# A change to a kernel

A Trainium2 kernel in Tile. Each change is traced through the code before it is run; then its result is given, and at the end why.

## The inputs

From the reference program:

~~~python
D_MODEL = 1024
BATCH = 1
SEQ = 256
DEPTH = 2
W_LRU = D_MODEL // 2
LRU_BLOCKS = 8
LRU_C = 8.0
CONV_K = 4
SSM_HEAD_DIM = 64
SSM_D_INNER = D_MODEL
SSM_HEADS = SSM_D_INNER // SSM_HEAD_DIM
SSM_GROUPS = 2
SSM_STATE = 128
SSM_CHUNK = 128
SSM_CONV_CH = SSM_D_INNER + 2 * SSM_GROUPS * SSM_STATE
ATTN_HEAD_DIM = 64
ATTN_Q_HEADS = (D_MODEL // 2) // ATTN_HEAD_DIM
ATTN_KV_HEADS = 2
WINDOW = 128
ATTN_BLOCK = WINDOW
MIX_WIDTH = W_LRU + SSM_D_INNER + ATTN_Q_HEADS * ATTN_HEAD_DIM
_SEG = (W_LRU, W_LRU,
        SSM_D_INNER, SSM_CONV_CH, SSM_HEADS,
        ATTN_Q_HEADS * ATTN_HEAD_DIM,
        ATTN_KV_HEADS * ATTN_HEAD_DIM,
        ATTN_KV_HEADS * ATTN_HEAD_DIM)
IN_COLS = sum(_SEG)
SPLIT_POINTS = tuple(int(v) for v in np.cumsum(_SEG)[:-1])
PEER_HEADS = 8
PEER_NKEYS = 128
PEER_EXPERTS = PEER_NKEYS * PEER_NKEYS
PEER_DKEY = 128
PEER_TOPK = 16
PEER_CHUNK = 128
DN_ALPHA = (2 * DEPTH) ** 0.25
DN_BETA = (8 * DEPTH) ** -0.25
LN_EPS = 1e-5
~~~

The reference program's inputs, by name, type and shape:

~~~text
x: float32 [1, 256, 1024]
emb_ln_g: float32 [1024]
emb_ln_b: float32 [1024]
w_in: float32 [2, 1024, 4368]
rg_conv_w: float32 [2, 4, 512]
rg_conv_b: float32 [2, 512]
rg_wa: float32 [2, 8, 64, 64]
rg_ba: float32 [2, 512]
rg_wx: float32 [2, 8, 64, 64]
rg_bx: float32 [2, 512]
rg_lambda: float32 [2, 512]
ssm_conv_w: float32 [2, 4, 1536]
ssm_conv_b: float32 [2, 1536]
ssm_dt_bias: float32 [2, 16]
ssm_a_log: float32 [2, 16]
ssm_d: float32 [2, 16]
ssm_norm_g: float32 [2, 1024]
attn_sinks: float32 [2, 8]
w_out: float32 [2, 2048, 1024]
ln1_g: float32 [2, 1024]
ln1_b: float32 [2, 1024]
peer_wq: float32 [2, 1024, 1024]
peer_keys: float32 [2, 2, 128, 64]
peer_u: float32 [2, 16384, 1024]
peer_v: float32 [2, 16384, 1024]
ln2_g: float32 [2, 1024]
ln2_b: float32 [2, 1024]
~~~

## The kernel

This version passes the check below. Parts that the changes do not touch are left out, as marked.

~~~python
from contextlib import ExitStack
import concourse.bass as bass
import concourse.tile as tile
from concourse import mybir
from concourse._compat import with_exitstack
F32 = mybir.dt.float32
F32R = mybir.dt.float32r
BF16 = mybir.dt.bfloat16
F16 = mybir.dt.float16
U32 = mybir.dt.uint32
AF = mybir.ActivationFunctionType
OP = mybir.AluOpType
AX = mybir.AxisListType
D = 1024
SEQ = 256
DEPTH = 2
KD = D // 128
EPS = 1e-5
ALPHA = float((2 * DEPTH) ** 0.25)
NEG = -1e30
N_XBC, N_Z, N_RGX, N_RGG, N_QKV = 12, 8, 4, 4, 6
N_IN = 1 + N_XBC + N_Z + N_RGX + N_RGG + N_QKV
N_OUT = 16
N_WQ = 8
N_W = N_IN + N_OUT + N_WQ
_PP = {}
# ... lines 27 to 31 left out
PPW = _off
_RB = {"dtb": (0, 16), "alog": (16, 16), "dsk": (32, 16), "sink": (48, 8)}
RBW = 56
R_RAW = 4
LOOK = 2
HEAD = 3
GS = float(2 ** 15)
PACE = 1.4
@with_exitstack
def trunk(ctx, tc, x, wst, ut, vr, pp_d, rb_d, lnrow, bd_d, keys_d, out):
    nc = tc.nc
    PE, ACT, DVE, POOL, SP = nc.tensor, nc.scalar, nc.vector, nc.gpsimd, nc.sync
    const = ctx.enter_context(tc.tile_pool(name="const", bufs=1))
    hpool = ctx.enter_context(tc.tile_pool(name="hpool", bufs=1))
    stream = ctx.enter_context(tc.tile_pool(name="stream", bufs=1))
    psum = ctx.enter_context(tc.tile_pool(name="psum", bufs=1, space=bass.MemoryType.PSUM))
    dram = ctx.enter_context(tc.tile_pool(name="dram", bufs=1, space=bass.MemoryType.DRAM))
    items = []
    index = {}
    def item(key, ap, kind="w"):
        index[key] = len(items)
        items.append((ap, kind))
    h_dram = []
    for l in range(DEPTH):
        hd = dram.tile([2, 128, D], F32, name=f"hd{l}")
        h_dram.append(hd)
    def row(i):
        return bass.AP(tensor=lnrow.tensor, offset=lnrow.offset + i * D, ap=[[0, 128], [1, D]])
    for l in range(DEPTH):
        for i in range(N_IN + N_OUT):
            item(("w", l, i), wst[l, i])
        item(("g1", l), row(2 + 4 * l), "r")
        item(("b1", l), row(3 + 4 * l), "r")
        for i in range(N_IN + N_OUT, N_W):
            item(("w", l, i), wst[l, i])
        for j in range(128):
            item(("u", l, j), ut[l, j])
        for j in range(128):
            item(("v", l, j), vr[l, :, j])
        for tb in range(2):
            item(("h", l, tb), h_dram[l][tb], "r")
        item(("g2", l), row(4 + 4 * l), "r")
        item(("b2", l), row(5 + 4 * l), "r")
    on_pool = set()
    for l in range(DEPTH):
        on_pool.update(index["w", l, i] for i in (0, 1, 14, 16, 18, N_IN + N_OUT, N_IN + N_OUT + 1))
        on_pool.update(index["u", l, j] for j in range(2, 52) if j % 3)
    st = dict(nd=0, ns=0)
    raws, splits, done = {}, {}, set()
    def pump_dma():
        first = 0
        while st["nd"] < len(items):
            n = st["nd"]
            if n - R_RAW >= 0 and (n - R_RAW) not in done:
                return
            raw = stream.tile([128, D], F32, name="raw", bufs=R_RAW)
            SP.dma_start(out=raw, in_=items[n][0])
            raws[n] = raw
            st["nd"] += 1
    def pump_split(upto):
        while st["ns"] <= min(upto, len(items) - 1):
            n = st["ns"]
            if items[n][1] == "w":
                pump_dma()
                if n not in raws:
                    return
                raw = raws.pop(n)
                hi = stream.tile([128, D], F32R, name="hi", bufs=LOOK + 1)
                lo = stream.tile([128, D], F32R, name="lo", bufs=LOOK + 1)
                ACT.activation(hi, raw, AF.Copy)
                (POOL if n in on_pool else DVE).tensor_tensor(lo, raw, hi.bitcast(F32), op=OP.subtract)
                splits[n] = (hi, lo)
                done.add(n)
                pump_dma()
            st["ns"] += 1
    def weights(key, ahead=True):
        n = index[key]
        pump_split(n)
        if ahead:
            pump_split(n + LOOK)
        return splits.pop(n)
    def rawtile(key):
        n = index[key]
        pump_dma()
        return raws[n]
    def rawdone(key):
        n = index[key]
        raws.pop(n)
        done.add(n)
        pump_dma()
    mixp = tc.tile_pool(name="mix0", bufs=1)
    mix = mixp.__enter__()
    jp = mix.tile([128, 128], F32, name="jp")
    POOL.iota(jp, pattern=[[1, 128]], base=0, channel_multiplier=-1, allow_small_or_imprecise_dtypes=True)
    ident = const.tile([128, 128], F32, name="ident")
    POOL.tensor_scalar(ident, jp, 0.0, None, op0=OP.is_equal)
    iota2 = const.tile([128, 128, 2], F16, name="iota2")
    iota16 = const.tile([128, 16, 16], BF16, name="iota16")
    identb = const.tile([128, 128], BF16, name="identb")
    tri_le = const.tile([128, 128], F32, name="tri_le")
    tri_gt = const.tile([128, 128], F32, name="tri_gt")
    tri_gr = const.tile([128, 128], F32R, name="tri_gr")
    mask0 = const.tile([128, 4, 128], BF16, name="mask0")
    mask1 = const.tile([128, 2, 2, 128], BF16, name="mask1")
    pp = const.tile([128, DEPTH, PPW], F32, name="pp")
    rb = const.tile([128, DEPTH, RBW], F32, name="rb")
    kbd = const.tile([128, DEPTH, 128], F32, name="kbd")
    def P(name, l, i, n=1):
        o, _ = _PP[name]
        return pp[:, l, o + i:o + i + n]
    def RB(name, l):
        o, w = _RB[name]
        return rb[:, l, o:o + w]
    def make_consts():
        POOL.iota(iota2, pattern=[[1, 128], [0, 2]], base=0, channel_multiplier=0, allow_small_or_imprecise_dtypes=True)
        POOL.iota(iota16, pattern=[[1, 16], [0, 16]], base=0, channel_multiplier=0, allow_small_or_imprecise_dtypes=True)
        POOL.tensor_scalar(identb, jp, 0.0, None, op0=OP.is_equal)
        POOL.tensor_scalar(tri_le, jp, 0.0, None, op0=OP.is_ge)
        POOL.tensor_scalar(tri_gt, jp, 0.0, None, op0=OP.is_lt)
        POOL.tensor_scalar(tri_gr, jp, 0.0, None, op0=OP.is_lt)
        for i in range(4):
            POOL.tensor_scalar(mask0[:, i, :], jp, 0.0, NEG, op0=OP.is_gt, op1=OP.mult)
        for i in range(2):
            POOL.tensor_scalar(mask1[:, i, 0, :], jp, 0.0, NEG, op0=OP.is_le, op1=OP.mult)
            POOL.tensor_scalar(mask1[:, i, 1, :], jp, 0.0, NEG, op0=OP.is_gt, op1=OP.mult)
    def load_params():
        POOL.dma_start(out=pp, in_=pp_d.rearrange("l p w -> p l w"))
        POOL.dma_start(out=rb, in_=bass.AP(tensor=rb_d.tensor, offset=rb_d.offset,
                                           ap=[[0, 128], [RBW, DEPTH], [1, RBW]]))
        for i in range(2):
            SP.dma_start(out=kbd[i * 64:(i + 1) * 64, :, :], in_=keys_d[:, i].rearrange("l d k -> d l k"))
    def mm(ps, lhsT, rhs, start, stop):
        PE.matmul(ps, lhsT, rhs, start=start, stop=stop)
    def bank(shape, name="w"):
        return psum.tile(shape, F32, name="w", bufs=4)
    def acc_bank():
        return psum.tile([128, 512], F32, name="acc", bufs=4)
    def layer_norm(h, pool, pre, gb, store, nxt=None, final=False, after=None, unit=1.0):
        ring = isinstance(gb[0], tuple)
        g, b = (rawtile(k) for k in gb) if ring else gb
        with tc.high_priority():
            hT = layer_norm_(h, pool, pre, g, b, store, nxt and index[nxt], final, after, unit)
        for k in gb if ring else ():
            rawdone(k)
        return hT
    warm = const.tile([128, 2], F32, name="warm")
    def load_sqrt(src):
        ACT.activation(warm[:, 1:2], src.bitcast(F32), AF.Sqrt, scale=0.0)
    def layer_norm_(h, pool, pre, g, b, store, nxt, final, after, unit):
        hT = None
        if not final:
            hTh = hpool.tile([128, KD, SEQ], F32R, name="hTh")
            hTl = hpool.tile([128, KD, SEQ], F32R, name="hTl")
            hT = (hTh, hTl)
        xg = pool.tile([128, 2, D], F32, name="sz")
        sq = pool.tile([128, 2, D], F32, name="xdt")
        sm = pool.tile([128, 2, 2], F32, name="ln_sm")
        mv = pool.tile([128, 2, 2], F32, name="ln_mv")
        nw = pool.tile([128, 2, 4], F32, name="ln_nw")
        stats = pool.tile([128, 2, 2, 6], F32, name="ln_st") if pre is None else None
        half = [slice(0, 512), slice(512, 1024)]
        pss = {}
        def n4(tb):
            return (nw[:, tb, i:i + 1] for i in range(4))
        def r(tb, c):
            if pre is None:
                DVE.bn_stats(stats[:, tb, c, :], h[:, tb, half[c]])
            else:
                pre(tb, c, sm[:, tb, c:c + 1])
        def mean(tb):
            if pre is None:
                DVE.bn_aggr(mv[:, tb, :], stats[:, tb].rearrange("p c s -> p (c s)"))
            else:
                DVE.tensor_scalar(mv[:, tb, 0:1], sm[:, tb, 0:1], sm[:, tb, 1:2], -1.0 / D, op0=OP.add, op1=OP.mult)
                ACT.activation(sq[:, tb, :], h[:, tb, :], AF.Square, bias=mv[:, tb, 0:1], accum_out=mv[:, tb, 1:2])
        def var(tb):
            v, s, y, t = n4(tb)
            if pre is None:
                DVE.tensor_scalar(v, mv[:, tb, 1:2], EPS, None, op0=OP.add)
            else:
                DVE.tensor_scalar(v, mv[:, tb, 1:2], 1.0 / (D * unit * unit), EPS, op0=OP.mult, op1=OP.add)
            ACT.activation(s, v, AF.Sqrt)
        def s1(tb, c):
            DVE.scalar_tensor_tensor(xg[:, tb, half[c]], h[:, tb, half[c]], mv[:, tb, 0:1], g[:, half[c]],
                                     op0=OP.subtract if pre is None else OP.add, op1=OP.mult)
        def nr(tb, i):
            v, s, y, t = n4(tb)
            if i == 0:
                DVE.reciprocal(y, s)
            elif i == 1:
                DVE.scalar_tensor_tensor(t, y, v, y, op0=OP.mult, op1=OP.mult)
            elif i == 2:
                DVE.tensor_scalar(t, t, -0.5 / unit, 1.5 / unit, op0=OP.mult, op1=OP.add)
            else:
                DVE.tensor_tensor(y, y, t, op=OP.mult)
        def s2(tb, c):
            v, s, y, t = n4(tb)
            DVE.scalar_tensor_tensor(h[:, tb, half[c]], xg[:, tb, half[c]], y, b[:, half[c]], op0=OP.mult, op1=OP.add)
            if final:
                SP.dma_start(out=store[tb][:, half[c]], in_=h[:, tb, half[c]])
                return
            ps = bank([128, 4, 128])
            for i in range(4):
                k = c * 4 + i
                PE.transpose(ps[:, i, :], h[:, tb, k * 128:(k + 1) * 128], ident)
            pss[tb, c] = ps
            ACT.activation(hTh[:, c * 4:c * 4 + 4, tb * 128:(tb + 1) * 128], ps, AF.Copy)
        def lo(tb, c):
            if not final:
                o = (slice(None), slice(c * 4, c * 4 + 4), slice(tb * 128, (tb + 1) * 128))
                DVE.tensor_tensor(hTl[o], pss[tb, c], hTh[o].bitcast(F32), op=OP.subtract)
        def p(i):
            if not final:
                pump_split(nxt + i)
        order = LN_ORDER[0 if pre is None else 2 if final else 1]
        with tc.manual_schedule(engines={DVE.engine, ACT.engine}):
            for f, *a in order:
                dict(r=r, m=mean, v=var, s=s1, n=nr, o=s2, l=lo, p=p)[f](*a)
            if after:
                after()
        if store is not None and not final:
            for tb in range(2):
                SP.dma_start(out=store[tb], in_=h[:, tb, :])
        return hT
    def seq(t):
        return [(w[0],) + tuple(int(ch) for ch in w[1:]) for w in t.split()]
    LN_ORDER = (
        seq("r00 r01 m0 v0 s00 s01 n00 r10 n01 r11 n02 m1 n03 v1 o00 o01 s10 n10 s11 n11 l00 n12 p1 n13 o10 o11 l01 l10 l11 p2"),
        seq("r00 r01 m0 s00 s01 v0 r10 n00 r11 n01 m1 n02 n03 o00 v1 o01 s10 n10 s11 n11 n12 n13 p1 o10 o11 l00 l01 l10 l11 p2"),
        seq("r00 r01 m0 s00 s01 v0 n00 n01 n02 r10 n03 r11 m1 s10 s11 v1 o00 n10 o01 n11 n12 n13 o10 o11"))
    class Background:
        def __init__(self):
            self.q = []
        def add(self, g):
            self.q.append(g)
        def step(self, n=1):
            while n and self.q:
                try:
                    next(self.q[0])
                    n -= 1
                except StopIteration:
                    self.q.pop(0)
        def drain(self):
            while self.q:
                self.step(1)
    def proj_T(w, hT, ps, first=False):
        hi, lo = w
        hTh, hTl = hT
        if first:
            for n, (a, b) in enumerate(((hi, hTh), (lo, hTh), (hi, hTl))):
                for k in range(KD):
                    mm(ps, a[:, k * 128:(k + 1) * 128], b[:, k, :], n == 0 and k == 0, n == 2 and k == KD - 1)
            return
        for k in range(KD):
            s = slice(k * 128, (k + 1) * 128)
            mm(ps, hi[:, s], hTh[:, k, :], k == 0, False)
            mm(ps, hi[:, s], hTl[:, k, :], False, False)
            mm(ps, lo[:, s], hTh[:, k, :], False, k == KD - 1)
    def newton_rsqrt(pool, v, n):
        s = pool.tile([128, n], F32, name="rs_s")
        y = pool.tile([128, n], F32, name="rs_y")
        ACT.activation(s, v, AF.Sqrt)
        DVE.reciprocal(y, s)
        DVE.tensor_tensor(s, y, y, op=OP.mult)
        DVE.tensor_tensor(s, s, v, op=OP.mult)
        DVE.tensor_scalar(s, s, -0.5, 1.5, op0=OP.mult, op1=OP.add)
        DVE.tensor_tensor(y, y, s, op=OP.mult)
        return y
    def log1p_exp_neg_abs(pool, o, xin, n, tag):
        a = pool.tile([128, n], F32, name=tag + "_a")
        e = pool.tile([128, n], F32, name=tag + "_e")
        q = pool.tile([128, n], F32, name=tag + "_q")
# ... lines 304 to 315 left out
    def layer_consts(l, mix):
        av = mix.tile([128, 16], F32, name="av")
        sp4 = mix.tile([128, 4], F32, name="sp4")
        sp8 = mix.tile([128, 4], F32, name="sp8")
        sp2 = mix.tile([128, 4], F32, name="sp2")
        hba = mix.tile([128, 8], F32, name="hba")
        lamn = mix.tile([128, 4], F32, name="lamn")
# ... lines 323 to 329 left out
    def mixer(l, mix, h, hT, pre):
        hTh, hTl = hT
        bg, bg2 = Background(), Background()
        yTh = mix.tile([128, 16, SEQ], F32R, name="yTh")
        yTl = mix.tile([128, 16, SEQ], F32R, name="yTl")
        xs = mix.tile([128, N_XBC, SEQ], F32, name="xs")
        dt = mix.tile([128, 2, 16], F32, name="dt")
        da = mix.tile([128, 2, 16], F32, name="da")
        das = mix.tile([128, 2, 2, 16], F32R, name="das")
        av, sp2, sp4, hba = pre if pre else layer_consts(l, mix)
        bda = mix.tile([128, 2, 4, 128], F32, name="bda")
        DVE.memset(bda, 0.0)
        for i in range(2):
            for hf in range(2):
                (POOL if l else SP).dma_start(out=bda[hf * 64:(hf + 1) * 64, i, :, hf * 64:(hf + 1) * 64],
                               in_=bd_d[l, i, hf].rearrange("b c d -> c b d"))
        odec = mix.tile([128, 2, 16], F32, name="odec")
        def dt_task(ps):
            dtT = mix.tile([16, SEQ], F32, name="dtT")
            ACT.activation(dtT, ps[0:16, :], AF.Copy)
            pd = bank([128, 2, 16])
            for tb in range(2):
                PE.transpose(pd[:, tb, :], dtT[:, tb * 128:(tb + 1) * 128], ident[0:16, 0:16])
            yield
            DVE.tensor_tensor(dt, pd, RB("dtb", l)[:, None, :].to_broadcast([128, 2, 16]), op=OP.add)
            dr = mix.tile([128, 2, 16], F32, name="dt_raw")
# ... lines 356 to 363 left out
        def conv(o, xp, w0, bias=None):
            if bias is None:
                DVE.tensor_scalar(o, xp[:, 0:SEQ], w0(0), None, op0=OP.mult)
            else:
                DVE.tensor_scalar(o, xp[:, 0:SEQ], w0(0), bias, op0=OP.mult, op1=OP.add)
            for i in range(1, 4):
                DVE.scalar_tensor_tensor(o, xp[:, i:i + SEQ], w0(i), o, op0=OP.mult, op1=OP.add)
        pads = []
        for i in range(4):
            xp_ = mix.tile([128, SEQ + 4], F32, name=f"xp{i}")
            POOL.memset(xp_[:, 0:4], 0.0)
            pads.append(xp_[:, 1:SEQ + 4])
        def ssm_conv(blk, xp):
            conv(xs[:, blk, :], xp, lambda i: P("scw", l, blk * 4 + i))
            ACT.activation(xs[:, blk, :], xs[:, blk, :], AF.Silu, bias=P("scb", l, blk))
            yield
        y = mix.tile([128, 2, D], F32, name="y")
        xdt = mix.tile([128, 2, D], F32, name="xdt")
        cbm = mix.tile([128, 2, 2, 128], F32, name="cbm")
        bnat = mix.tile([128, 2, 128], F32, name="bnat")
        sz = mix.tile([128, 2, D], F32, name="sz")
        hd = lambda ap: ap.rearrange("p (h d) -> p h d", d=64)
        bc = lambda ap, n: ap[:, :, None].to_broadcast([128, n, 64])
        def ssm_core():
            pb = bank([128, 2, 128])
            for g in range(2):
                PE.transpose(pb[:, g, :], xs[:, 8 + g, 0:128], ident)
            pc = bank([128, 2, 2, 128])
            for c in range(2):
                ts = slice(c * 128, (c + 1) * 128)
                for g in range(2):
                    mm(pc[:, c, g, :], xs[:, 8 + g, ts], xs[:, 10 + g, ts], True, True)
            yield
            ACT.activation(bnat, pb, AF.Copy)
# ... lines 398 to 403 left out
            for i in range(5):
                if i < 4:
                    c, q = units[i]
                    pt = bank([128, 4, 128])
                    for b in range(4):
                        PE.transpose(pt[:, b, :], xs[:, q * 4 + b, c * 128:(c + 1) * 128], ident)
                    pts[i] = pt
                if i == 4:
                    pe_ = bank([128, 2, 16])
                    mm(pe_[:, 0, :], tri_gt, da[:, 0, :], True, True)
                    mm(pe_[:, 1, :], tri_le, da[:, 1, :], True, True)
                    ACT.activation(odec, pe_, AF.Exp)
                yield
# ... lines 417 to 426 left out
            for g in range(2):
                cs = slice(g * 512, (g + 1) * 512)
                ps = bank([128, 512])
                mm(ps, bnat[:, g, :], xdd[:, cs], True, True)
                yield
                ACT.activation(sts[:, cs], ps, AF.Copy)
            for g in range(2):
                cs = slice(g * 512, (g + 1) * 512)
                ps = bank([128, 512])
                mm(ps, xs[:, 10 + g, 128:256], sts[:, cs], True, True)
                yield
                tmp = mix.tile([128, 512], F32, name="yoff")
# ... lines 439 to 441 left out
            def seg(c, q):
                srs = []
                for i in range(2):
                    sr = mix.tile([128, 4, 128], F32R, name="sr", bufs=2)
                    DVE.tensor_tensor(sr, tri_le[:, None, :].to_broadcast([128, 4, 128]),
                                      das[:, i, c, q * 4:q * 4 + 4, None].bitcast(F32).to_broadcast([128, 4, 128]),
                                      op=OP.mult)
                    srs.append(sr)
                return srs
            def dec(sr):
                ps = bank([128, 512])
                for i in range(2):
                    mm(ps, tri_gr, sr[i].rearrange("p a b -> p (a b)"), i == 0, i == 1)
                e = mix.tile([128, 4, 128], F32, name="dece", bufs=2)
                ACT.activation(e.rearrange("p a b -> p (a b)"), ps, AF.Exp)
                return e
# ... lines 458 to 481 left out
        def ssm_final():
            ss = mix.tile([128, 4], F32, name="ss")
            for tb in range(2):
                DVE.tensor_tensor(y[:, tb, :], y[:, tb, :], sz[:, tb, :], op=OP.mult)
                yield
                for g in range(2):
                    cs = slice(g * 512, (g + 1) * 512)
                    ACT.activation(sz[:, tb, cs], y[:, tb, cs], AF.Square,
                                   accum_out=ss[:, tb * 2 + g:tb * 2 + g + 1])
            yield
            DVE.tensor_scalar(ss, ss, 1.0 / 512.0, EPS, op0=OP.mult, op1=OP.add)
            r = newton_rsqrt(mix, ss, 4)
            yield
            for tb in range(2):
                for g in range(2):
                    cs = slice(g * 512, (g + 1) * 512)
                    DVE.tensor_scalar(y[:, tb, cs], y[:, tb, cs], r[:, tb * 2 + g:tb * 2 + g + 1], None, op0=OP.mult)
                yield
            for bp in range(4):
                ps = bank([128, 2, 2, 128])
                for i in range(2):
                    b = bp * 2 + i
                    for tb in range(2):
                        PE.transpose(ps[:, i, tb, :], y[:, tb, b * 128:(b + 1) * 128], ident)
                yield
                for i in range(2):
                    b = bp * 2 + i
                    src = ps[:, i].rearrange("p a b -> p (a b)")
                    ACT.activation(yTh[:, 8 + b, :], src, AF.Copy, scale=P("ng", l, b))
                    DVE.scalar_tensor_tensor(yTl[:, 8 + b, :], src, P("ng", l, b), yTh[:, 8 + b, :].bitcast(F32),
                                             op0=OP.mult, op1=OP.subtract)
                yield
        xc = mix.tile([128, 4, SEQ], F32, name="xc")
        gg = mix.tile([128, 4, SEQ], F32, name="gg")
        rr = mix.tile([128, 4, SEQ], F32, name="rr")
        ii = mix.tile([128, 4, SEQ], F32, name="ii")
        aa = mix.tile([128, 4, SEQ], F32, name="aa")
        def rg_conv(blk, xp):
            conv(xc[:, blk, :], xp, lambda i: P("rgw", l, blk * 4 + i), P("rgb", l, blk))
            yield
        def rg_core():
            ACT.activation(gg.rearrange("p a b -> p (a b)"), gg.rearrange("p a b -> p (a b)"), AF.Gelu_apprx_tanh)
            for blk in range(4):
                ps = bank([128, 2, SEQ])
                mm(ps[:, 0, :], bda[:, 0, blk, :], xc[:, blk, :], True, True)
                mm(ps[:, 1, :], bda[:, 1, blk, :], xc[:, blk, :], True, True)
                yield
                ACT.activation(rr[:, blk, :], ps[:, 0, :], AF.Tanh, bias=hba[:, blk:blk + 1], scale=0.5)
# ... lines 530 to 535 left out
            for hf in range(2):
                s2 = slice(hf * 2, hf * 2 + 2)
                xc_, ii_, rr_, aa_, gg_ = (t[:, s2].rearrange("p a b -> p (a b)") for t in (xc, ii, rr, aa, gg))
                DVE.scalar_tensor_tensor(rr_, aa_, 1.0, rr_, op0=OP.add, op1=OP.mult)
                DVE.scalar_tensor_tensor(ii_, ii_, 1.0, xc_, op0=OP.add, op1=OP.mult)
# ... lines 541 to 546 left out
            for hf in range(2):
                s2 = slice(hf * 2, hf * 2 + 2)
                xc_, ii_, rr_, aa_, gg_ = (t[:, s2].rearrange("p a b -> p (a b)") for t in (xc, ii, rr, aa, gg))
                DVE.tensor_tensor(ii_, ii_, xc_, op=OP.mult)
                for blk in (hf * 2, hf * 2 + 1):
                    DVE.tensor_tensor_scan(rr[:, blk, :], aa[:, blk, :], ii[:, blk, :], 0.0, op0=OP.mult, op1=OP.add)
                yield
                DVE.tensor_tensor(rr_, rr_, gg_, op=OP.mult)
                ACT.activation(yTh[:, s2, :], rr[:, s2, :], AF.Copy)
                DVE.tensor_tensor(yTl[:, s2, :], rr[:, s2, :], yTh[:, s2, :].bitcast(F32), op=OP.subtract)
                yield
        qT = mix.tile([128, 4, SEQ], F32, name="qT")
        kT = mix.tile([128, SEQ], F32, name="kT")
        vT = mix.tile([128, SEQ], F32, name="vT")
        vn = mix.tile([128, 2, 128], F32, name="vn")
        def attn():
            pv = bank([128, 2, 128])
            for i in range(2):
                PE.transpose(pv[:, i, :], vT[:, i * 128:(i + 1) * 128], ident)
# ... lines 566 to 568 left out
            small = mix.tile([128, 4, 2, 8], F32, name="at_small")
# ... lines 570 to 572 left out
            def shape(n):
                return 4 // (n + 1), 128 * (n + 1)
            def heads(ap, n, s_):
                per, _ = shape(n)
                return ap.rearrange("p (v h) -> p v h", v=2)[:, :, s_ * per:(s_ + 1) * per]
            def stage_a(n, s_):
                qs = slice(n * 128, (n + 1) * 128)
                per, w = shape(n)
                msk = mask0.rearrange("p a b -> p (a b)") if n == 0 else mask1.rearrange("p a b c -> p (a b c)")
                pss = [bank([128, per, w]) for _ in range(2)]
                with tc.manual_schedule(engines={PE.engine}):
                    for ps in pss:
                        mm(ps.rearrange("p a b -> p (a b)"), identb, msk, True, False)
                    for i in range(per):
                        for kv in range(2):
                            hs = slice(kv * 64, (kv + 1) * 64)
                            mm(pss[kv][:, i, :], qT[hs, s_ * per + i, qs], kT[hs, 0:w], False, i == per - 1)
                state[n, s_] = pss
            def stage_b(n, s_):
                per, w = shape(n)
                pr = mix.tile([128, 2, 512], F32, name="probs", bufs=2)
# ... lines 594 to 607 left out
            def stage_c(n, s_):
                pr = state[n, s_]
                per, w = shape(n)
                r = heads(rs[:, n, :], n, s_)
                DVE.tensor_tensor(r, r, heads(es[:, n, :], n, s_), op=OP.add)
                DVE.reciprocal(r, r)
                prf = pr.rearrange("p v (h w) -> p v h w", w=w)
                DVE.tensor_tensor(prf, prf, r[:, :, :, None].to_broadcast([128, 2, per, w]), op=OP.mult)
            def stage_d(n, s_):
                pr = state[n, s_]
                pTs = []
                for x in range(2):
                    pt = bank([128, 4, 128])
                    for i in range(4):
                        src = pr[:, x, i * 128:(i + 1) * 128] if n == 0 else \
                            pr[:, i // 2, (i % 2) * 256 + x * 128:(i % 2) * 256 + x * 128 + 128]
                        PE.transpose(pt[:, i, :], src, ident)
                    pT = mix.tile([128, 512], F32, name="pT", bufs=2)
# ... lines 626 to 628 left out
            def stage_e(n, s_):
                qs = slice(n * 128, (n + 1) * 128)
                per, w = shape(n)
                pTs = state.pop((n, s_))
                po = bank([128, per, 128])
                with tc.manual_schedule(engines={PE.engine}):
                    for kk in range(n + 1):
                        for kv in range(2):
                            hs = slice(kv * 64, (kv + 1) * 64)
                            src = pTs[kv] if n == 0 else pTs[kk][:, kv * 256:(kv + 1) * 256]
                            mm(po[hs].rearrange("p a b -> p (a b)"), vn[:, kk, hs], src, kk == 0, kk == n)
                ys = slice(4 + s_ * per, 4 + (s_ + 1) * per)
                ACT.activation(yTh[:, ys, qs], po, AF.Copy)
                DVE.tensor_tensor(yTl[:, ys, qs], po, yTh[:, ys, qs].bitcast(F32), op=OP.subtract)
            for st_, u in ("a0 b0 a1 c0 b1 d0 a2 c1 e0 b2 d1 c2 e1 d2 e2").split():
                dict(a=stage_a, b=stage_b, c=stage_c, d=stage_d, e=stage_e)[st_](*units[int(u)])
                yield
        order = [8, 9, 10, 11, 0, 1, 2, 3, 4, 5, 6, 7]
        for n, blk in enumerate(order):
            ps = acc_bank()[:, 0:SEQ]
            proj_T(weights(("w", l, n if n < 4 else n + 1)), hT, ps, n == 0)
            xp = pads[n % 4]
            ACT.activation(xp[:, 3:3 + SEQ], ps, AF.Copy)
# ... lines 652 to 678 left out
        for i in range(6):
            ps = acc_bank()[:, 0:SEQ]
            proj_T(weights(("w", l, n0 + i)), hT, ps)
            dst = qT[:, i, :] if i < 4 else (kT if i == 4 else vT)
            ACT.activation(dst, ps, AF.Copy)
            bg.step(RA)
            bg2.step(RB2)
        n0 += N_QKV
        bg2.add(attn())
        for nh in range(2):
            pz = [acc_bank() for _ in range(2)]
            for kp in range(4):
                hi, lo = weights(("w", l, n0 + nh * 4 + kp))
                for kk in range(2):
                    k = kp * 2 + kk
                    cs = slice(kk * 512, (kk + 1) * 512)
                    for tb in range(2):
                        ts = slice(tb * 128, (tb + 1) * 128)
                        mm(pz[tb], hTh[:, k, ts], hi[:, cs], k == 0, False)
                        mm(pz[tb], hTh[:, k, ts], lo[:, cs], False, False)
                        mm(pz[tb], hTl[:, k, ts], hi[:, cs], False, k == KD - 1)
                bg.step(RA)
                bg2.step(RB2)
            for tb in range(2):
                ACT.activation(sz[:, tb, nh * 512:(nh + 1) * 512], pz[tb], AF.Silu)
        n0 += N_Z
        bg.add(ssm_final())
        po = [[acc_bank() for _ in range(2)] for _ in range(2)]
        oorder = list(range(0, 16))
        def out_mm(i, kb, w, tb):
            hi, lo = w
            ts = slice(tb * 128, (tb + 1) * 128)
            for nh in range(2):
                cs = slice(nh * 512, (nh + 1) * 512)
                mm(po[tb][nh], yTh[:, kb, ts], hi[:, cs], i == 0, False)
                mm(po[tb][nh], yTh[:, kb, ts], lo[:, cs], False, False)
                mm(po[tb][nh], yTl[:, kb, ts], hi[:, cs], False, i == N_OUT - 1)
        for i, kb in enumerate(oorder):
            if i == N_OUT - HEAD:
                break
            need = {0: "rg_core", 4: "attn", 8: "ssm_final"}.get(kb)
            w = weights(("w", l, n0 + i))
            while need and any(g.__name__ == need for g in bg.q + bg2.q):
                (bg if need == "ssm_final" else bg2).step(1)
            for tb in range(2):
                out_mm(i, kb, w, tb)
            bg.step(RA)
            bg2.step(RB2)
        bg.drain()
        last = [(i, weights(("w", l, n0 + i), False)) for i in range(N_OUT - HEAD, N_OUT)]
        load_sqrt(last[0][1][0][:, 0:1])
        for tb in range(2):
            for i, w in last:
                out_mm(i, oorder[i], w, tb)
        return po
    RA, RB2, RX = 2, 2, 1
    def peer(l, pool, hT):
        hTh, hTl = hT
        act = pool.tile([128, 64, SEQ, 2], F32, name="act")
        TG = 4
        ijT = pool.tile([128, SEQ // TG, 2, TG], F16, name="ijT")
        gT = pool.tile([128, SEQ // TG, 2, TG], F16, name="gT")
        def view(slot, n):
            return act.rearrange("p a t e -> p (a t e)")[:, slot * SEQ:(slot + n) * SEQ]
        qT = view(120, 8).rearrange("p (a b) -> p a b", b=SEQ)
        for hh in range(8):
            ps = acc_bank()[:, 0:SEQ]
            proj_T(weights(("w", l, N_IN + N_OUT + hh)), hT, ps, hh == 0)
            ACT.activation(qT[:, hh, :], ps, AF.Copy)
        scs = [view(104 + 8 * tb, 8).rearrange("p (h i k) -> p h i k", i=2, k=128) for tb in range(2)]
        for tb in range(2):
            for hq in range(2):
                ps = [bank([128, 4, 128]) for _ in range(2)]
                with tc.manual_schedule(engines={PE.engine}):
                    for hh in range(4):
                        for i in range(2):
                            hs = slice(i * 64, (i + 1) * 64)
                            mm(ps[i][:, hh, :], qT[hs, hq * 4 + hh, tb * 128:(tb + 1) * 128], kbd[hs, l, :],
                               True, True)
                for i in range(2):
                    ACT.activation(scs[tb][:, hq * 4:hq * 4 + 4, i, :], ps[i], AF.Copy)
        def top16(vals, idx, src):
            DVE.max(vals[:, 0:8], src)
            DVE.max_index(idx[:, 0:8], vals[:, 0:8], src)
            DVE.match_replace(src, vals[:, 0:8], src, -3e38)
            DVE.max(vals[:, 8:16], src)
            DVE.max_index(idx[:, 8:16], vals[:, 8:16], src)
        def routing(tb, stage):
            base = 92
            tv = view(base, 1).rearrange("p (h i k) -> p h i k", i=2, k=16)
            ti = view(base + 1, 1).bitcast(U32).rearrange("p (h i k) -> p h i k", i=2, k=16)
            tf = view(base + 2, 1).bitcast(BF16)[:, 0:256].rearrange("p (h i k) -> p h i k", i=2, k=16)
            pab = view(base + 2, 1).bitcast(BF16)[:, 256:512].rearrange("p (c x) -> p c x", c=2)
            bs = view(base + 3, 1)[:, 0:128].rearrange("p (h k) -> p h k", k=16)
            bp = view(base + 3, 1)[:, 128:256].bitcast(U32)
            px = view(base + 4, 1)[:, 0:128].bitcast(U32)
            py = view(base + 4, 1)[:, 128:256].bitcast(U32)
            fx = view(base + 5, 1)[:, 0:128]
            fy = view(base + 5, 1)[:, 128:256]
            fp = view(base + 6, 1)[:, 0:128]
            sm = view(base + 6, 1)[:, 128:144]
            ex = view(base + 7, 1)[:, 0:128].rearrange("p (h k) -> p h k", k=16)
            gr = view(base + 7, 1)[:, 128:256]
            cand = view(88, 4)[:, 0:896].rearrange("p (h k) -> p h k", k=112)
            oh = view(84, 4).bitcast(BF16).rearrange("p (a x) -> p a x", a=16)
            tx = view(80, 4).bitcast(BF16).rearrange("p (a h k) -> p a h k", a=16, k=16)
            sc = scs[tb]
            if stage == 0:
                for hh in range(8):
                    for i in range(2):
                        top16(tv[:, hh, i, :], ti[:, hh, i, :], sc[:, hh, i, :])
                        yield
                return
            if stage == 2:
                yield from select(tb, tf, pab, bs, bp, px, py, fx, fy, fp, sm, ex, gr, oh, tx)
                return
            DVE.tensor_copy(tf, ti)
            DVE.tensor_tensor(cand[:, :, 0:64].rearrange("p h (a b) -> p h a b", b=16),
                              tv[:, :, 0, 0:4, None].to_broadcast([128, 8, 4, 16]),
                              tv[:, :, 1, None, :].to_broadcast([128, 8, 4, 16]), op=OP.add)
            DVE.tensor_tensor(cand[:, :, 64:112].rearrange("p h (a b) -> p h a b", b=4),
                              tv[:, :, 0, 4:16, None].to_broadcast([128, 8, 12, 4]),
                              tv[:, :, 1, None, 0:4].to_broadcast([128, 8, 12, 4]), op=OP.add)
            yield
            for hh in range(8):
                top16(bs[:, hh, :], bp[:, hh * 16:hh * 16 + 16], cand[:, hh, :])
                yield
        def select(tb, tf, pab, bs, bp, px, py, fx, fy, fp, sm, ex, gr, oh, tx):
# ... lines 807 to 822 left out
            DVE.tensor_tensor(ex, ex, sm[:, 8:16, None].to_broadcast([128, 8, 16]), op=OP.mult)
            yield
            gs = slice(tb * 128 // TG, (tb + 1) * 128 // TG)
            grp = lambda ap: ap.rearrange("p (g t) -> p g t", t=TG)
            for i in range(2):
                ACT.activation(tx, tf[:, :, i, :, None].to_broadcast([128, 8, 16, 16]).rearrange("p h a k -> p a h k"),
                               AF.Copy)
                DVE.tensor_tensor(oh.rearrange("p a (h k) -> p a h k", k=16),
                                  pab[:, i, None, :].to_broadcast([128, 16, 128]).rearrange("p a (h k) -> p a h k", k=16),
                                  iota16[:, :, None, :].to_broadcast([128, 16, 8, 16]), op=OP.is_equal)
                yield
                DVE.tensor_tensor(oh, oh, tx.rearrange("p a h k -> p a (h k)"), op=OP.mult)
                for _ in range(3):
                    yield
                ps = bank([128, 128])
                for a in range(16):
                    mm(ps, oh[:, a, :], identb, a == 0, a == 15)
                ACT.activation(ijT[:, gs, i, :], grp(ps), AF.Copy)
                yield
            ps = bank([128, 128])
            PE.transpose(ps, ex.rearrange("p h k -> p (h k)"), ident)
            yield
            ACT.activation(gT[:, gs, 0, :], grp(ps), AF.Copy, scale=GS)
            DVE.scalar_tensor_tensor(grp(gr), grp(ps), GS, gT[:, gs, 0, :], op0=OP.mult, op1=OP.subtract)
            ACT.activation(gT[:, gs, 1, :], grp(gr), AF.Copy)
            yield
        state = dict(c=0, t=0, n=0)
        def gates(t0):
            g = t0 // TG
            eq = pool.tile([128, 2, TG // 2, 128, 2], F16, name="eq", bufs=2)
            A = pool.tile([128, 2, TG // 2, 128, 2], F16, name="ga", bufs=2)
            sh = [128, TG, 128, 2]
            def pairs(ap):
                return ap.rearrange("p c (a e) -> p (c a) e", e=2)[:, :, None, :].to_broadcast(sh)
            DVE.tensor_tensor(eq.rearrange("p c a k e -> p (c a) k e"), iota2[:, None, :, :].to_broadcast(sh),
                              pairs(ijT[:, g]), op=OP.is_equal)
            DVE.tensor_tensor(A.rearrange("p c a k e -> p c (a k) e"),
                              eq[:, 0].rearrange("p a k e -> p (a k) e")[:, None].to_broadcast([128, 2, TG * 64, 2]),
                              pairs(gT[:, g]), op=OP.mult)
            return A, eq
        def wmm(A, eq):
            ps = bank([128, TG, 128])
            for i in range(TG):
                for c in range(2):
                    mm(ps[:, i, :], A[:, c, i // 2, :, i % 2], eq[:, 1, i // 2, :, i % 2], c == 0, c == 1)
            return ps
        def apply(t0, ps):
            c = state["c"]
            v = act[:, :, t0:t0 + TG, :].rearrange("p a t e -> p t a e")
            g = ps.rearrange("p t (a e) -> p t a e", e=2)
            c //= 2
            if c > 0:
                DVE.tensor_tensor(v[:, :, 0:c], v[:, :, 0:c], g[:, :, 0:c], op=OP.mult)
            if c < 64:
                ACT.activation(v[:, :, c:64], g[:, :, c:64], AF.Copy)
            state["t"] = t0 + TG
        def wgen():
            prev = {}
            ng = SEQ // TG
            for i in range(ng + 2):
                if i < ng:
                    prev[i] = gates(i * TG)
                if 0 <= i - 1 < ng:
                    prev[i - 1] = wmm(*prev[i - 1])
                if i >= 2:
                    apply((i - 2) * TG, prev.pop(i - 2))
                state["n"] = i + 1
                yield
        def uevac(jp_, ps):
            j = jp_ * 2
            a = act[:, jp_].rearrange("p t e -> p e t")
            t = state["t"]
            if t > 0:
                ACT.activation(ps[:, :, 0:t], ps[:, :, 0:t], AF.Gelu)
                DVE.tensor_tensor(a[:, :, 0:t], a[:, :, 0:t], ps[:, :, 0:t], op=OP.mult)
            if t < SEQ:
                ACT.activation(a[:, :, t:SEQ], ps[:, :, t:SEQ], AF.Gelu)
            state["c"] = j + 2
        def route():
            for stage in range(2):
                for _ in routing(0, stage):
                    yield 1.0
            choice = routing(0, 2)
            for _ in routing(1, 0):
                more = next(choice, 0) is None
                yield 1.5 if more else 1.0
            for _ in choice:
                yield 0.5
            for _ in routing(1, 1):
                yield 1.0
            for _ in routing(1, 2):
                yield 0.5
        bg = Background()
        bg.add(wgen())
        credit = 0.0
        steps = route()
        order = tc.manual_schedule(engines={DVE.engine})
        order.__enter__()
        for jp_ in range(64):
            ps = psum.tile([128, 2, SEQ], F32, name="acc", bufs=4)
            for i in range(2):
                j = jp_ * 2 + i
                proj_T(weights(("u", l, j)), hT, ps[:, i, :])
                if steps:
                    credit += PACE
                    while steps and credit > 0:
                        w = next(steps, None)
                        if w is None:
                            steps, credit = None, 0.0
                            order.__exit__(None, None, None)
                        else:
                            credit -= w
                else:
                    credit += min(1.0, (SEQ // TG + 3 - state["n"]) / (128 - j))
                    if credit >= 1:
# ... lines 938 to 942 left out
        early = [[pool.tile([128, w], F32R, name=nm, bufs=2) for _ in range(2)]
                 for nm, w in (("eq", 512), ("ga", 512))]
        ring = []
        def gslot(jp_):
            if jp_ < 2:
                return early[jp_]
            if not ring:
                ring.extend(hpool.tile([128, 4, 2 * SEQ], F32R, name=nm) for nm in ("hTh", "hTl"))
            return [r[:, jp_ % 4, :] for r in ring]
        def gsplit(jp_):
            gh, gl = gslot(jp_)
            gh, gl = (g.rearrange("p (e t) -> p e t", e=2) for g in (gh, gl))
            src = act[:, jp_].rearrange("p t e -> p e t")
            ACT.activation(gh, src, AF.Copy)
            DVE.tensor_tensor(gl, src, gh.bitcast(F32), op=OP.subtract)
        for jp_ in range(2):
            gsplit(jp_)
        def v_mm(j, w, tb):
            hi, lo = w
            o = (j % 2) * SEQ + tb * 128
            a, b = (g[:, o:o + 128] for g in gslot(j // 2))
            for nh in range(2):
                cs = slice(nh * 512, (nh + 1) * 512)
                mm(po[tb][nh], a, hi[:, cs], j == 0, False)
                mm(po[tb][nh], a, lo[:, cs], False, False)
                mm(po[tb][nh], b, hi[:, cs], False, j == 127)
        for j in range(128 - HEAD):
            if j % 2 == 0 and j // 2 + 2 < 64:
                gsplit(j // 2 + 2)
            w = weights(("v", l, j))
            for tb in range(2):
                v_mm(j, w, tb)
        last = [(j, weights(("v", l, j), False)) for j in range(128 - HEAD, 128)]
        load_sqrt(last[0][1][0][:, 0:1])
        for tb in range(2):
            for j, w in last:
                v_mm(j, w, tb)
        return po
    h = mix.tile([128, 2, D], F32, name="h")
    gb = mix.tile([128, 2, D], F32, name="y")
    for i in range(2):
        SP.dma_start(out=h[:, i, :], in_=x[i * 128:(i + 1) * 128, :])
        SP.dma_start(out=gb[:, i, :], in_=row(i))
    pump_dma()
    load_params()
    consts = []
    hT = layer_norm(h, mix, None, (gb[:, 0, :], gb[:, 1, :]), None, ("w", 0, 0),
                    after=lambda: consts.append(layer_consts(0, mix)))
    make_consts()
    for l in range(DEPTH):
        po = mixer(l, mix, h, hT, consts.pop() if consts else None)
        def resid(tb, nh, acc, po=po, h=h):
            cs = slice(nh * 512, (nh + 1) * 512)
            DVE.scalar_tensor_tensor(h[:, tb, cs], h[:, tb, cs], ALPHA, po[tb][nh], op0=OP.mult, op1=OP.add,
                                     accum_out=acc)
        hT = layer_norm(h, mix, resid, (("g1", l), ("b1", l)), h_dram[l], ("w", l, N_IN + N_OUT))
        mixp.__exit__(None, None, None)
        with tc.tile_pool(name=f"peer{l}", bufs=1) as pool:
            po = peer(l, pool, hT)
        mixp = tc.tile_pool(name=f"mix{l + 1}", bufs=1)
        mix = mixp.__enter__()
        h = mix.tile([128, 2, D], F32, name="h")
        def resid2(tb, nh, acc, po=po, h=h, l=l):
            cs = slice(nh * 512, (nh + 1) * 512)
            DVE.scalar_tensor_tensor(h[:, tb, cs], rawtile(("h", l, tb))[:, cs], ALPHA * GS, po[tb][nh],
                                     op0=OP.mult, op1=OP.add, accum_out=acc)
            if nh:
                rawdone(("h", l, tb))
        last = l == DEPTH - 1
        outs = [out[tb * 128:(tb + 1) * 128, :] for tb in range(2)]
        hT = layer_norm(h, mix, resid2, (("g2", l), ("b2", l)), outs if last else None,
                        None if last else ("w", l + 1, 0), final=last, unit=GS)
    mixp.__exit__(None, None, None)
def _layout(inp):
    import numpy as np
    L = DEPTH
# ... lines 1019 to 1026 left out
    def blocks(a):
        n = a.shape[2] // 128
        return a.reshape(L, KD, 128, n, 128).transpose(0, 3, 2, 1, 4).reshape(L, n, 128, D)
    def headperm(a, axis):
        s = list(a.shape)
        v = a.reshape(s[:axis] + [2, 4, 64] + s[axis + 1:])
        return np.swapaxes(v, axis, axis + 1).reshape(s)
# ... lines 1034 to 1044 left out
    def chan(a):
        a = np.asarray(a)
        return a.reshape(L, a.shape[1] // 128, 128).transpose(0, 2, 1)
    def taps(a):
        a = np.asarray(a)
        n = a.shape[2] // 128
        return a.reshape(L, 4, n, 128).transpose(0, 3, 2, 1).reshape(L, 128, 4 * n)
# ... lines 1052 to 1064 left out
def kernel(**inputs):
# ... lines 1066 to 1069 left out
    for name, a in _layout(inputs).items():
        arrays[f"in_{name}"] = a
        args.append(nc.dram_tensor(f"in_{name}", a.shape, mybir.dt.from_np(a.dtype), kind="ExternalInput").ap())
    args.append(nc.dram_tensor("out", (SEQ, D), F32, kind="ExternalOutput").ap())
# ... lines 1074 to 1078 left out
~~~

## The check

Each version is built for the chip and then run in the instruction-level simulator with its race detector on. The run must end, and the outputs must be finite and agree with the reference within bounds. A version can fail by a data race, a semaphore race, a deadlock, NaN or inf, wrong values, a read of memory that it has not written, or a refusal by the build. The simulator fills memory that was never written with NaN and refuses most reads of bytes that still belong to an earlier tile. Tile gives a tile its slot at its first write; tiles of one tag take their slots in the order in which the code first writes them, while other ready work may be reordered; a deadlock over slots is found when the kernel is built.

## Change 1, to the kernel above

~~~diff
--- before.py
+++ after.py
@@ -74,8 +74,8 @@
         item(("b2", l), row(5 + 4 * l), "r")
     on_pool = set()
     for l in range(DEPTH):
-        on_pool.update(index["w", l, i] for i in (0, 1, 14, 16, 18, N_IN + N_OUT, N_IN + N_OUT + 1))
-        on_pool.update(index["u", l, j] for j in range(2, 52) if j % 3)
+        on_pool.update(index["w", l, i] for i in (14, 16, 18))
+        on_pool.update(index["u", l, j] for j in range(2, 48) if j % 3 and not 14 <= j < 34)
     st = dict(nd=0, ns=0)
     raws, splits, done = {}, {}, set()
     def pump_dma():
@@ -125,9 +125,10 @@
     POOL.iota(jp, pattern=[[1, 128]], base=0, channel_multiplier=-1, allow_small_or_imprecise_dtypes=True)
     ident = const.tile([128, 128], F32, name="ident")
     POOL.tensor_scalar(ident, jp, 0.0, None, op0=OP.is_equal)
+    identb = const.tile([128, 128], BF16, name="identb")
+    POOL.tensor_scalar(identb, jp, 0.0, None, op0=OP.is_equal)
     iota2 = const.tile([128, 128, 2], F16, name="iota2")
     iota16 = const.tile([128, 16, 16], BF16, name="iota16")
-    identb = const.tile([128, 128], BF16, name="identb")
     tri_le = const.tile([128, 128], F32, name="tri_le")
     tri_gt = const.tile([128, 128], F32, name="tri_gt")
     tri_gr = const.tile([128, 128], F32R, name="tri_gr")
@@ -145,7 +146,6 @@
     def make_consts():
         POOL.iota(iota2, pattern=[[1, 128], [0, 2]], base=0, channel_multiplier=0, allow_small_or_imprecise_dtypes=True)
         POOL.iota(iota16, pattern=[[1, 16], [0, 16]], base=0, channel_multiplier=0, allow_small_or_imprecise_dtypes=True)
-        POOL.tensor_scalar(identb, jp, 0.0, None, op0=OP.is_equal)
         POOL.tensor_scalar(tri_le, jp, 0.0, None, op0=OP.is_ge)
         POOL.tensor_scalar(tri_gt, jp, 0.0, None, op0=OP.is_lt)
         POOL.tensor_scalar(tri_gr, jp, 0.0, None, op0=OP.is_lt)
@@ -243,10 +243,13 @@
         def p(i):
             if not final:
                 pump_split(nxt + i)
+        def keep(tb, n):
+            for _ in range(n):
+                mm(bank([128, 512]), identb, h[:, tb, 768:1024].bitcast(BF16), True, True)
         order = LN_ORDER[0 if pre is None else 2 if final else 1]
         with tc.manual_schedule(engines={DVE.engine, ACT.engine}):
             for f, *a in order:
-                dict(r=r, m=mean, v=var, s=s1, n=nr, o=s2, l=lo, p=p)[f](*a)
+                dict(r=r, m=mean, v=var, s=s1, n=nr, o=s2, l=lo, p=p, k=keep)[f](*a)
             if after:
                 after()
         if store is not None and not final:
@@ -256,9 +259,9 @@
     def seq(t):
         return [(w[0],) + tuple(int(ch) for ch in w[1:]) for w in t.split()]
     LN_ORDER = (
-        seq("r00 r01 m0 v0 s00 s01 n00 r10 n01 r11 n02 m1 n03 v1 o00 o01 s10 n10 s11 n11 l00 n12 p1 n13 o10 o11 l01 l10 l11 p2"),
-        seq("r00 r01 m0 s00 s01 v0 r10 n00 r11 n01 m1 n02 n03 o00 v1 o01 s10 n10 s11 n11 n12 n13 p1 o10 o11 l00 l01 l10 l11 p2"),
-        seq("r00 r01 m0 s00 s01 v0 n00 n01 n02 r10 n03 r11 m1 s10 s11 v1 o00 n10 o01 n11 n12 n13 o10 o11"))
+        seq("r00 r01 m0 v0 s00 s01 n00 n01 r10 n02 r11 n03 m1 v1 o00 s10 o01 s11 n10 n11 n12 n13 o10 p0 o11 l00 l01 l10 l11 p1 p2"),
+        seq("r00 r01 m0 s00 s01 v0 r10 n00 n01 n02 n03 o00 o01 k08 r11 m1 s10 s11 v1 l00 n10 n11 n12 n13 o10 o11 p0 l01 l10 l11 p1 p2"),
+        seq("r00 r01 m0 s00 s01 v0 r10 n00 n01 n02 n03 o00 o01 r11 m1 s10 s11 v1 n10 n11 n12 n13 o10 o11"))
     class Background:
         def __init__(self):
             self.q = []
@@ -705,10 +708,10 @@
         bg.add(ssm_final())
         po = [[acc_bank() for _ in range(2)] for _ in range(2)]
         oorder = list(range(0, 16))
-        def out_mm(i, kb, w, tb):
+        def out_mm(i, kb, w, tb, nhs=(0, 1)):
             hi, lo = w
             ts = slice(tb * 128, (tb + 1) * 128)
-            for nh in range(2):
+            for nh in nhs:
                 cs = slice(nh * 512, (nh + 1) * 512)
                 mm(po[tb][nh], yTh[:, kb, ts], hi[:, cs], i == 0, False)
                 mm(po[tb][nh], yTh[:, kb, ts], lo[:, cs], False, False)
@@ -728,8 +731,9 @@
         last = [(i, weights(("w", l, n0 + i), False)) for i in range(N_OUT - HEAD, N_OUT)]
         load_sqrt(last[0][1][0][:, 0:1])
         for tb in range(2):
-            for i, w in last:
-                out_mm(i, oorder[i], w, tb)
+            for nh in range(2):
+                for i, w in last:
+                    out_mm(i, oorder[i], w, tb, (nh,))
         return po
     RA, RB2, RX = 2, 2, 1
     def peer(l, pool, hT):
@@ -832,7 +836,7 @@
                                   iota16[:, :, None, :].to_broadcast([128, 16, 8, 16]), op=OP.is_equal)
                 yield
                 DVE.tensor_tensor(oh, oh, tx.rearrange("p a h k -> p a (h k)"), op=OP.mult)
-                for _ in range(3):
+                for _ in range(4):
                     yield
                 ps = bank([128, 128])
                 for a in range(16):
@@ -905,7 +909,7 @@
             choice = routing(0, 2)
             for _ in routing(1, 0):
                 more = next(choice, 0) is None
-                yield 1.5 if more else 1.0
+                yield 2.2 if more else 1.0
             for _ in choice:
                 yield 0.5
             for _ in routing(1, 1):
@@ -957,11 +961,11 @@
             DVE.tensor_tensor(gl, src, gh.bitcast(F32), op=OP.subtract)
         for jp_ in range(2):
             gsplit(jp_)
-        def v_mm(j, w, tb):
+        def v_mm(j, w, tb, nhs=(0, 1)):
             hi, lo = w
             o = (j % 2) * SEQ + tb * 128
             a, b = (g[:, o:o + 128] for g in gslot(j // 2))
-            for nh in range(2):
+            for nh in nhs:
                 cs = slice(nh * 512, (nh + 1) * 512)
                 mm(po[tb][nh], a, hi[:, cs], j == 0, False)
                 mm(po[tb][nh], a, lo[:, cs], False, False)
@@ -975,8 +979,9 @@
         last = [(j, weights(("v", l, j), False)) for j in range(128 - HEAD, 128)]
         load_sqrt(last[0][1][0][:, 0:1])
         for tb in range(2):
-            for j, w in last:
-                v_mm(j, w, tb)
+            for nh in range(2):
+                for j, w in last:
+                    v_mm(j, w, tb, (nh,))
         return po
     h = mix.tile([128, 2, D], F32, name="h")
     gb = mix.tile([128, 2, D], F32, name="y")
~~~

### Trace

1. The diff, hunk by hunk.
 - `on_pool`: fewer `lo` subtracts on POOL. Weights 0, 1, `N_IN + N_OUT`, +1 and some "u" items move to DVE.
 - `identb`: tile and write move up beside `ident`; the write in `make_consts` goes.
 - `keep(tb, n)`: n matmuls into tag "w" banks, reading `identb` and `h[:, tb, 768:1024]` as BF16. Dispatch gains `k`.
 - `LN_ORDER`: three new orders, with `p0` added and `k08` in order 1.
 - `out_mm`, `v_mm`: an `nhs` argument; the last HEAD blocks go bank by bank.
 - `select`: 4 empty yields instead of 3. `route`: 2.2 instead of 1.5.

2. `on_pool`. The line `(POOL if n in on_pool else DVE).tensor_tensor(lo, raw, hi.bitcast(F32), ...)` reads SBUF tiles that both engines can reach, so either is legal. Can DVE, under a manual order, wait on a later DVE item? In `peer`, `weights(j)` prepares j+2 before `proj_T(j)`. With three slots, `lo` j+2 takes the slot of j-1, whose matmuls were traced earlier. Multiples of 3 already put such subtracts in this DVE order, and the new ones (j=14, 16, 17, ... 32) wait only on a DMA, an earlier ACT copy and those matmuls. None waits on a later DVE item.

3. `identb`. `POOL.tensor_scalar(identb, jp, 0.0, None, op0=OP.is_equal)` now follows the `iota` into `jp`. One write precedes all reads, including `keep`, and the `const` pool still holds one tile of that name.

4. `keep` operands. `seq("k08")` gives ('k', 0, 8), so `keep(0, 8)`. Stationary: [128,128] BF16. Moving: 256 fp32 columns viewed as 512 BF16. Output: [128,512] F32 = 2048 bytes, one bank, the limit that the Trainium skill's PSUM page gives. Who wrote the bytes? `o01` writes `h[:, 0, 512:1024]` and precedes `k08`; `o10` and `o11` touch tb 1 only. The read is therefore of final, written bytes.

5. `keep` values. Is the product finite? The low half of an fp32 word read as BF16 has exponent bits all ones in about 1 of 256 words. Over 128 x 256 = 32768 words that is about 128 NaN or inf inputs, and 0 times inf against the identity spreads NaN down a column. So PSUM does receive NaN. Who reads it? The bank tile has no reader. The slot's next tenant is another `keep` or a transpose or matmul group: transposes of `o10`/`o11` overwrite, and the printed matmul groups begin with start true. The Trainium skill's PSUM page says a `first_mm` matmul overwrites while clearing the bits, so no residue is added. Outputs remain finite; whether the simulator objects to a NaN in an unread product is not settled by the printed lines.

6. Slots of tag "w", order 1, `bufs=4`. `o00` and `o01` take two and hold them until `l00` and `l01`. The eight `keep` tiles have only their writing matmul, so each is free once it ends, and two free slots carry all eight. `l00` then frees a third slot before `o10` and `o11`. Could `keep` demand a slot held by `o01`, while `l01` sits behind `p0`, whose `hi` sits behind `o11` on ACT? That cycle needs fixed rotation of slots. Slots come from a pool of free ones, where tile k2 can have k0's slot, so the cycle does not form.

7. Order 0: `o00 s10 o01 s11 n10 n11 n12 n13 o10 p0 o11 l00`. Four banks are held by `o00`, `o01`, `o10`, `o11`, and none is asked for beyond them before `l00`. DVE at `p0` waits for ACT's `hi`, behind the `o10` copy, which waits for PE in the third bank; nothing returns to DVE later than `o10`. All r, m, v, s, n, o, l entries occur once per half, with producers first: `v1` before `n10`, `n03` before `o00`.

8. Order 1: r00 r01 m0 s00 s01 v0 r10 n00..n03 o00 o01 k08 r11 m1 s10 s11 v1 l00 n10..n13 o10 o11 p0 l01 l10 l11 p1 p2. `r11` needs `po[1][1]`; its matmuls precede and depend on nothing in this order. At `p0`, `hi` needs a slot of the last three weights, freed by matmuls that `r11` has already awaited. In order 2, `r11` precedes `m1`, `m1` precedes `s10`, and `n13` precedes `o10`.

9. The raw ring. After the mixer: g1 = n, b1 = n+1, query weights n+2, n+3, n+4. With `R_RAW = 4`, n+2 and n+3 load; n+4 needs g1 done, so `p2` returns quietly. `p0` and `p1` succeed. After `peer` in layer 0: h0 = m, h1 = m+1, g2 = m+2, b2 = m+3, the next weights m+4, m+5. `r01` and `r11` mark h0 and h1 done before `p0`, so both weights load; m+6 needs g2, and `p2` returns.

10. Regrouped tails. For i = 13, 14, 15 each bank `po[tb][nh]` gets its three blocks in the same inner order; start (i == 0) is not among them and stop falls on i == 15. In `v_mm`, j = 125, 126, 127 with stop at 127, and `gslot(62)` and `gslot(63)` were filled. The bank's sums do not change.

11. Routing pace. Scratch lies in `act` from slot 80, and `uevac(jp)` writes slots 2jp and 2jp+1, so routing must end before jp = 40, j about 80. Costs: 16 + 9 = 25 for tb 0; 16 x 2.2 = 35.2; then 9; `select` has 15 printed yields plus x among left-out lines. The sum is about 76 + x, over 1.4 per j: j near 55 to 62 for x up to 10. That is short of 80. Left-over `choice` steps are drained before `routing(1, 1)` rewrites `tf`. `wgen` then has about 66 of its 66 trips' worth at worst; lines 938 to 942 that may drain it are left out.

12. Weighing. No order cycle, stale read or changed sum was found. The riskiest new access is `keep`'s read of raw fp32 bits as BF16, which makes NaN in PSUM. `mm(bank([128, 512]), ...)` leaves that tile without a reader, and later groups overwrite it. A pass is expected, with the remaining doubt on a non-finite check of intermediate values, then on slots.

Verdict before the run: it passes the check (chance of passing: 66 in 100).

### Result

The version produced NaN or inf.

~~~text
NonfiniteError: h_91 has 131 nan elements, 0.19989013671875%
~~~

## Trying a fix

Step 5 counted these NaN or inf inputs. The message's 131 at 0.19989% gives 65,536 elements, the 128 x 512 BF16 view of `h` that `keep` feeds to its matmul. So the operand itself is refused. The repair must read `h` as the F32 it holds, keeping the eight matmuls.

~~~diff
--- before.py
+++ after.py
@@ -246,5 +246,5 @@
         def keep(tb, n):
             for _ in range(n):
-                mm(bank([128, 512]), identb, h[:, tb, 768:1024].bitcast(BF16), True, True)
+                mm(bank([128, 256]), ident, h[:, tb, 768:1024], True, True)
         order = LN_ORDER[0 if pre is None else 2 if final else 1]
         with tc.manual_schedule(engines={DVE.engine, ACT.engine}):
~~~

`ident` and `h` are both F32, a pairing that the transposes of `o01` already use, and `o01` has written finite values there. Each product is 256 F32 columns, half a bank, so slots and their order stay as traced. The eight matmuls still depend on `o01`. The remaining risk is a fault that the early stop hid: the new layer-norm orders, or the routing pace against `uevac`, which rests partly on left-out lines. Chance of passing: 85 in 100.

The patched version passed the check.

The pass confirms that an F32 read of `h` ends the refusal; the patched version was not run on a chip. The patch cures the fault, since the operand now holds the finite values that `o01` wrote, and adds no order. It gives up the BF16 form and 256 of the 512 moving columns. The earlier `identb` write now serves no reader in `keep`. No hunk was tested alone. The try says that the repair must read `h` as F32; that is one way, and the run does not show it to be the only one, since the message asks only for an operand with finite elements.

## Why change 1 failed

The ground comes from the message: the operand of `keep`'s matmul, with its non-finite elements, is refused here, although nothing reads the product. Before the change, the layer norm fed `h` to TensorE as the F32 that it holds, in the transposes of `s2`.

A chip would likely give the right output from the failing version too (not run): `keep`'s bank has no reader, and a later `first_mm` matmul overwrites it.

The trace in hindsight. Step 5 counted the non-finite inputs nearly right, then turned to who reads the product. It left open whether a NaN in an unread product is refused, and did not ask the same of the operand. The printed check names "NaN or inf" as a failure of its own beside wrong values, and the operand holds them before any product exists. The expected count should have outweighed the missing reader. Step 12 named this access the riskiest and kept a doubt over a non-finite check, but still let the absence of a reader decide. The patched version shows that `keep` and `k08` could stay, with `h` read as F32, `ident` in place of `identb`, and a product of 256 columns.

Step 2 leaves out that "u" items 49 and 50 also move to DVE, since the range now ends at 48; its argument covers them too.

To carry over. When a change feeds fp32 data to a matmul through a narrower float `bitcast`, work out how often the low halves form NaN or inf, and treat the operand itself as subject to a finiteness check even if nothing reads the result.
